# A change to a kernel

A Trainium2 kernel in raw Bass. Each change is traced through the code before it is run; then its result is given, and at the end why.

## The inputs

From the reference program:

~~~python
D_MODEL = 1024
BATCH = 1
SEQ = 256
DEPTH = 1
MIX_WIDTH = D_MODEL
CONV_CH = MIX_WIDTH // 2
RWKV_CH = MIX_WIDTH - CONV_CH
RWKV_HEAD = 64
RWKV_HEADS = RWKV_CH // RWKV_HEAD
CONV_WIDTH = 31
LORA_W = 64
LORA_A = 64
LORA_G = 128
RWKV_PROJ = 3 * RWKV_CH + LORA_W + LORA_A + LORA_G
IN_PROJ = 2 * CONV_CH + RWKV_PROJ
RWKV_SPLITS = [RWKV_CH, 2 * RWKV_CH, 3 * RWKV_CH, 3 * RWKV_CH + LORA_W, 3 * RWKV_CH + LORA_W + LORA_A]
PEER_HEADS = 8
PEER_NKEYS = 128
PEER_EXPERTS = PEER_NKEYS * PEER_NKEYS
PEER_DQ = 256
PEER_TOPK = 16
PEER_CHUNK = 128
RMS_EPS = 1e-6
LN_EPS = 1e-5
GN_EPS = 64e-5
F32 = jnp.float32
HEAD_DIM = 128
DSA_HEADS = 4
MOBA_HEADS = 4
IDX_HEADS = 8
IDX_DIM = 64
DSA_TOPK_MAX = 256
MOBA_BLOCK = 256
MOBA_TOPK = 3
D_FF = -(-8 * D_MODEL // 768) * 256
ROPE_THETA = 10000.0
EPS = 1e-6
NEG = -1e30
DSA_Q_BLOCK = 128
MOBA_Q_BLOCK = 32
DSA_W = DSA_HEADS * HEAD_DIM
MOBA_W = MOBA_HEADS * HEAD_DIM
IN_W = sum(IN_SIZES)
N_MOD = 6
def setup_inputs(seed=0):
    out = dict(first_inputs(seed))
    for name, value in second_inputs(seed + 1).items():
        if name != "x":
            out[name + "_2"] = value
    return out
def setup_inputs(seed=0):
    import zlib
    import numpy as np
    out = dict(_drawn_inputs(seed))
    spreads = {}
    factors = {'norm_mix_g': 4.509,
     'conv_dw_b': 5.268,
     'conv_ln_w': 6.759,
     'conv_ln_b': 6.914,
     'rwkv_w2': 2.905,
     'rwkv_a0': 4.147,
     'rwkv_k_k': 3.416,
     'rwkv_k_a': 3.591,
     'rwkv_gn_w': 7.424,
     'rwkv_gn_b': 7.369,
     'norm_ffn_g': 8.0,
     'g_mix_norm_2': 5.077,
     'g_ffn_norm_2': 4.07,
     'g_q_dsa_2': 8.0,
     'g_k_dsa_2': 8.0,
     'g_q_moba_2': 8.0,
     'g_k_moba_2': 8.0}
    for name, (base, spread) in spreads.items():
        noise = np.random.default_rng([zlib.crc32(name.encode()), seed]).standard_normal(out[name].shape)
        drawn = base * np.exp(spread * noise) if base else spread * noise
        out[name] = __import__('jax').numpy.asarray(drawn.astype(out[name].dtype))
    for name, factor in factors.items():
        out[name] = (out[name] * factor).astype(out[name].dtype)
    return out
~~~

## The kernel

This version passes the check below. Parts that the changes do not touch are left out, as marked.

~~~python
from contextlib import ExitStack
import numpy as np
import concourse.bass as bass
from concourse import mybir
ALU = mybir.AluOpType
ACT = mybir.ActivationFunctionType
F32 = mybir.dt.float32
U32 = mybir.dt.uint32
F32R = mybir.dt.float32r
AX_X = mybir.AxisListType.X
P = 128
D = 1024
KT = D // P
T = 256
TT = T // P
CH = 512
# ... lines 17 to 21 left out
HEADS, NKEYS, TOPK = 8, 128, 16
NSEL = HEADS * TOPK
DSA_TOPK = 64
FF = 2816
FT = FF // P
HD = 128
NEG = -1e30
TAKEN = -3e38
RMS_EPS, LN_EPS, GN_EPS = 1e-6, 1e-5, 64e-5
RING = 4
# ... lines 32 to 50 left out
SLOTS = {}
# ... lines 52 to 55 left out
    SLOTS[_name] = (_n, _w)
    _n += _w
NSLOTS = _n
W2 = [SLOTS["w_in2"][0] + i for i in (0, 1, 2, 4, 5, 7, 8, 9, 11, 12, 15, 16)]
# ... lines 60 to 102 left out
def build(nc, xT_in, vecs_in, consts_in, slots_in, experts_in, out):
    with ExitStack() as ctx:
        def sb(name, shape, dt=F32):
            return ctx.enter_context(nc.sbuf_tensor(name, shape, dt))
        def sem(name):
            return ctx.enter_context(nc.semaphore(name))
        psum = [ctx.enter_context(nc.psum_tensor(f"bank{i}", [P, 512], F32)) for i in range(8)]
# ... lines 110 to 112 left out
        uT = sb("uT", [P, KT, T])
        mixT = sb("mixT", [P, KT, T])
# ... lines 115 to 144 left out
        ident, ones, bones = cst("ident"), cst("ones"), cst("bones")
        slot_loaded = [sem(f"slot_loaded{i}") for i in range(RING)]
        slot_used = [sem(f"slot_used{i}") for i in range(RING)]
        def slot(n, width=512, kts=KT, rounded=False):
            return (ring_r if rounded else ring)[:, n % RING, 0:kts * width].rearrange("p (k n) -> p k n", k=kts)
        def wait_slot(eng, n):
            eng.wait_ge(slot_loaded[n % RING], 16 * (n // RING + 1))
# ... lines 152 to 159 left out
        def after(name, part=None):
# ... lines 161 to 178 left out
        GV = [(0, [SLOTS["ada"][0] + j for j in range(4)]), (0, [SLOTS["ada_b"][0] + j for j in range(4)]),
# ... lines 180 to 235 left out
        FIRST_DOT = 16
# ... lines 237 to 247 left out
        def add_bias(dve, first, last):
            dve.wait_ge(dots_done, last)
            cols = slice(FIRST_DOT + first, FIRST_DOT + last)
            return dve.tensor_tensor(mod2[:, cols], mod2[:, cols], vcol("b_mod_2", FIRST_DOT + first, last - first), ALU.add)
# ... lines 252 to 313 left out
        PLAIN = 2
# ... lines 315 to 330 left out
            def _(sp):
                sp.dma_start(vec[:], vecs_in).then_inc(vec_ready, 16)
                load_slots(sp, 0, 1)
                sp.dma_start(con[:], consts_in).then_inc(con_ready, 16)
                sp.dma_start(xT[:], xT_in).then_inc(x_ready, 16)
                load_slots(sp, 1, after("ada"))
# ... lines 337 to 349 left out
            def _(pe):
                pe.wait_ge(c_ready, 2)
                pe_mod(pe, 0, 0, 2)
                pe.wait_ge(con_ready, 16)
                pe_sum_squares(pe)
                pe_mod(pe, 0, 2, KT)
                pe_mod_cols(pe, 0)
# ... lines 357 to 374 left out
        split_hi, split_lo, split_xhi, split_xlo = (sem("split_" + x) for x in ("hi", "lo", "xhi", "xlo"))
# ... lines 376 to 401 left out
            def act_prime(self, act, first=0, last=3):
                for i in range(first, last):
                    self.act_hi(act, i)
            def dve_prime(self, dve, first=0, last=3):
                for i in range(first, last):
                    self.dve_lo(dve, i)
# ... lines 408 to 425 left out
            def dve_lo(self, dve, i):
                if i < len(self.pieces):
                    dve.wait_ge(self.hi_made, self.base + i + 1)
                    dve.tensor_tensor(self.weights(i, True), self.weights(i), self.part(i),
                                      ALU.subtract).then_inc(self.lo_made, 1)
# ... lines 431 to 453 left out
        LEAD = 3
# ... lines 455 to 479 left out
            def _(sp):
                load_slots(sp, after("ada"), after("w_in_b"))
            @block.gpsimd
            def _(pool):
                pool.memset(pB[:, :, 0:1], 0.0).then_inc(in_zero, 1)
                pool.memset(ypad[:, :, 0:TAPS - 1], 0.0).then_inc(in_zero, 1)
                pool.memset(ypad[:, :, PAD - 2:PAD], 0.0).then_inc(in_zero, 1)
                pool.memset(dec[:, :, :, 0:1], 1.0).then_inc(in_zero, 1)
# ... lines 488 to 700 left out
        rc_mm, rc_ev, rc_copy, rc_y, rc_var, rc_sd = (sem(f"rc_{x}") for x in ("mm", "ev", "copy", "y", "var", "sd"))
        HEAD = (slice(0, 64), slice(64, 128))
        SBANKS = 5
# ... lines 704 to 728 left out
        def tiles4(bank, n=C):
# ... lines 730 to 732 left out
            def _(sp):
                for b in range(4):
                    for a, at, first, last in TAP_AT[b]:
                        for s in range(4):
                            sp.dma_start(a[32 * s:32 * s + 32, at:at + WIDE * (last - first)].rearrange(
                                "p (c x) -> p c x", x=WIDE), ypad[32 * b:32 * b + 32, first:last, s:s + WIDE]
                                         ).then_inc(cv_loaded, 16)
                load_slots(sp, after("w_in_b"), after("ada_b"))
# ... lines 741 to 1030 left out
        def residual_split(tag, name, tiles, kts, rhs, at, width=512, **how):
# ... lines 1032 to 1034 left out
        def residual_block(tag, name, tiles, rhs, gates, load, at, width=512, kts=KT, buffers=6, x_split=None,
# ... lines 1036 to 1039 left out
            mm = sp3.mm
            with nc.Block() as block:
                @block.sync
                def _(sp):
                    if early_rows:
                        for j in range(4):
                            sp.dma_start(early[:, j, :], slots_in[EARLY_ROWS + j]).then_inc(early_loaded[j], 16)
                        sp.wait_ge(split_xlo, sp3.xbase + KT // 2)
                        sp.dma_start(mixT[:, :, :].rearrange("p a t -> p (a t)"), slots_in[KEYS_AT][:, 0:2 * HEADS * NKEYS]
                                     ).then_inc(keys_loaded, 16)
                    load_slots(sp, *load)
                @block.tensor
                def _(pe):
                    for i in range(len(tiles)):
                        sp3.pe_products(pe, i, psum[i][:, 0:T], wait_x=squares,
                                        late=last_parts if i == 0 else ()).then_inc(mm, 1)
                    if squares:
                        pe_sum_rest(pe)
# ... lines 1058 to 1160 left out
        PLAIN = 2
# ... lines 1162 to 1178 left out
        with nc.Block() as block:
            @block.sync
            def _(sp):
                load_slots(sp, after("w_out"), SLOTS["w_in2"][0])
                last = NROW - 1
                sp.wait_ge(row_loaded[last % GRING], 16 * (last // GRING + 1))
                load_slots(sp, SLOTS["w_in2"][0], after("w_q"))
# ... lines 1186 to 1200 left out
            def _(pe):
# ... lines 1202 to 1206 left out
                def scores(h):
# ... lines 1208 to 1296 left out
            def _(act):
# ... lines 1298 to 1303 left out
                def squares(tt, first=0, last=KT):
                    for k in range(first, last):
                        act.wait_ge(px_out, KT * tt + k + 1)
                        act.activation(uT[:, k, half_tile(tt)], xT[:, k, half_tile(tt)], ACT.Square,
                                       scale=D ** -0.5).then_inc(px_sq, 1)
                    for k in range(max(first, GSQ_DVE), last):
                        act.activation(gsq[:, k, half_tile(tt)], xT[:, k, half_tile(tt)], ACT.Square,
                                       scale=fgsq[:, k:k + 1]).then_inc(px_gsqa, 1)
# ... lines 1312 to 1365 left out
            def _(dve):
# ... lines 1367 to 1492 left out
                for h in range(HEADS):
                    for tt in range(TT):
                        for k in range(TOPK):
                            r, n = row_of(h, tt, k), tt * TOPK + k
                            dve.wait_ge(row_loaded[r % GRING], 16 * (r // GRING + 1))
                            dve.tensor_tensor_reduce(rows[:, r % GRING, 0:D], rows[:, r % GRING, 0:D], utok[:, tt, :],
                                                     1.0, 0.0, ALU.mult, ALU.add, hdot[:, r:r + 1]).then_inc(dotted, 1)
# ... lines 1500 to 1550 left out
        qk = area(0, 16, T)
        qki = area(4096, 5, T)
        vtok = area(5376, 2, TT, CH)
        sgate = area(7424, 2 * KT, T)
        wi = area(11520, TT, HEADS)
        IDX_SCALE = (8 ** -0.5) * (64 ** -0.5)
# ... lines 1557 to 1572 stand in the diff
                    buffers=4, x_at=17696)
# ... lines 1574 to 1580 stand in the diff
            act.copy(whi[:, k, :], slot(n)[:, k, :]).then_inc(tok_hi, 1)
        def dve_token(dve, s, half):
            n, k = W2[s], slice(4 * half, 4 * half + 4)
            dve.wait_ge(tok_hi, 2 * TOKENS.index(s) + half + 1)
            dve.tensor_tensor(slot(n, rounded=True)[:, k, :], slot(n)[:, k, :], whi[:, k, :],
                              ALU.subtract).then_inc(tok_lo, 1)
        cos, sin = (rope[:, 0:T], rope[:, 512:512 + T]), (rope[:, T:512], rope[:, 512 + T:1024])
        causal = rope[:, 1024:1536].rearrange("p (t s) -> p t s", t=TT)
        rot = (rope[:, 1536:1664], rope[:, 1664:1792])
# ... lines 1590 to 1627 stand in the diff
                sp.dma_start(rope, slots_in[ROPE_AT][:, 0:1792]).then_inc(rope_loaded, 16)
                load_slots(sp, after("w_q"), after("w_in2"))
            @block.tensor
# ... lines 1631 to 1647 stand in the diff
                    for j in range(2):
                        ins = pe.matmul(bank[:, j * T:(j + 1) * T], ones, rs[:, p % 4, j, :], start=True, stop=True)
                    ins.then_inc(hr["mm"], 1)
                def flips(p):
                    bank = aux_bank("flip", p)
# ... lines 1653 to 1659 stand in the diff
                    ins.then_inc(hr["mm"], 1)
                def index_scores(j):
                    tt, h = j // HEADS, j % HEADS
                    half = slice(64 * (h % 2), 64 * (h % 2) + 64)
                    bank = aux_bank("score", j)
# ... lines 1665 to 1698 stand in the diff
                        flips(FLIP_AFTER[n])
# ... lines 1700 to 1705 stand in the diff
                            pe.wait_ge(wide_out, 1)
                        pe.matmul(psum[7][:, :], ones, wide[:, 512 * (n - 2):512 * (n - 1)], start=True,
                                  stop=True).then_inc(wide_mm, 1)
            @block.scalar
            def _(act):
                def squares(p):
                    act.wait_ge(i2_ev, LAST_OF[p] + 1)
                    if p >= 4:
# ... lines 1714 to 1756 stand in the diff
                def normalize(p):
                    dve.wait_ge(hr["rec"], p + 1)
                    for j in range(2):
# ... lines 1760 to 1770 stand in the diff
                    v(dve.tensor_tensor(x, x, cos[which].unsqueeze(1).to_broadcast(size), ALU.mult))
                    dve.wait_ge(hr["read"], TURNS.index(p) + 1)
                    dve.tensor_tensor(x, x, turned[:, 0:n, :], ALU.add).then_inc(hr["fin"], 1)
                    dve.wait_ge(hr["fin"], TURNS.index(p) + 1)
                def accumulate(j):
                    tt, h = j // HEADS, j % HEADS
                    dve.wait_ge(ix_relu, j + 1)
                    if h:
                        dve.wait_ge(ix_acc, j)
                    dst = score[:, tt, 0:width[tt]]
                    prev = causal[:, tt, 0:width[tt]] if h == 0 else dst
                    dve.scalar_tensor_tensor(dst, relu[:, j % 4, 0:width[tt]], wi[:, tt, h:h + 1], prev,
                                             ALU.mult, ALU.add).then_inc(ix_acc, 1)
                def top_round(r):
                    for op in range(2):
                        for tt in range(TT):
                            src = score if r == 0 else left
                            if r == 0 and op == 0:
                                dve.wait_ge(ix_acc, TT * HEADS)
                            else:
                                dve.wait_ge(ix_top, 4 * r + 2 * op + tt - 1)
                            if op == 0:
                                ins = dve.max(max8[:, tt, :], src[:, tt, 0:width[tt]])
                            else:
# ... lines 1795 to 1800 stand in the diff
                                             ALU.mult, ALU.mult)
                for half in range(2):
                    dve.tensor_tensor(wide[:, 512 * half:512 * half + 512].rearrange("p (a b) -> p a b", a=4),
                                      ident.unsqueeze(1).to_broadcast([P, 4, P]),
# ... lines 1805 to 1820 stand in the diff
                        turn(TURN_AT[n])
# ... lines 1822 to 1930 stand in the diff
            @block.sync
            def _(sp):
                load_slots(sp, after("w_in2"), after("w_br"))
            @block.tensor
            def _(pe):
                for n in range(16):
                    if n >= 8:
                        pe.wait_ge(br_ev, n - 7)
                    wbr.pe_products(pe, n, psum[n % 8][:, 0:T], 4 * (n // 8)).then_inc(br_mm, 1)
            @block.scalar
            def _(act):
                wbr.act_x(act)
                for n in range(LEAD, 16):
# ... lines 1944 to 1952 stand in the diff
            @block.vector
            def _(dve):
                s0 = SLOTS["w_br"][0]
                wbr.dve_x(dve)
                for n in range(16):
                    b, m = n // 8, n % 8
                    wbr.dve_lo(dve, n + LEAD)
                    if n in (3, 5, 7):
                        o2.dve_prime(dve, (n - 3) // 2, (n - 1) // 2)
                    dve.wait_ge(br_mm, n + 1)
# ... lines 1963 to 1968 stand in the diff
                    if b:
                        dve.wait_ge(br_ev, n + 1)
                        dve.tensor_tensor(merged[:, m, :], merged[:, m, :], dst, ALU.add).then_inc(br_t, 1)
# ... lines 1972 to 1977 left out
        gu_mm, gu_act, gu_ev = sem("gu_mm"), sem("gu_act"), sem("gu_ev")
# ... lines 1979 to 1983 left out
        ff_hi = sem("ff_hi")
# ... lines 1985 to 1990 left out
        with nc.Block() as block:
            @block.sync
            def _(sp):
                load_slots(sp, after("mod_late"), after("w_gu"))
            @block.tensor
            def _(pe):
                keep_busy(pe, 8)
                pe.wait_ge(split_lo, wgu.base + LEAD)
                for k in range(KT):
                    pe.wait_ge(split_xlo, wgu.xbase + k + 1)
                    for n in range(LEAD):
                        hi, lo, dst = wgu.part(n), wgu.weights(n, True), psum[n][:, 0:T]
# ... lines 2003 to 2007 left out
                for n in range(LEAD, 4 * NGU):
# ... lines 2009 to 2014 left out
                    wgu.pe_products(pe, n, psum[n % 8][:, 0:T], wait_x=False).then_inc(gu_mm, 1)
            @block.scalar
            def _(act):
                ffn2_norm.act_rstd(act)
                for k in range(KT):
                    act.wait_ge(nm_n, KT * ffn2_norm.n + k + 1)
                    act.activation(wgu.xh[:, k, :], uT[:, k, :], ACT.Identity,
                                   bias=ffn2_norm.shifts[:, k:k + 1]).then_inc(split_xhi, 1)
# ... lines 2023 to 2035 left out
            def _(dve):
# ... lines 2037 to 2048 left out
                for m in range(4 * NGU):
# ... lines 2050 to 2058 left out
                    if j >= 2:
# ... lines 2060 to 2063 left out
                        if j == 3:
                            dve.sem_inc(slot_used[GU[s] % RING], 1)
# ... lines 2066 to 2071 left out
        out_done = sem("out_done")
        with nc.Block() as block:
            @block.sync
            def _(sp):
                sp.dma_start(out, xT[:]).then_inc(out_done, 16)
                sp.wait_ge(out_done, 16)
STOP = None
def kernel(**inputs):
# ... lines 2080 to 2082 left out
    def cols(a):
# ... lines 2084 to 2086 left out
    def tiles(n, a):
        k = a.shape[0] // P
        slots[n, :, 0:k * a.shape[1]] = a.reshape(k, P, -1).transpose(1, 0, 2).reshape(P, -1)
    def fill(name, a, width=512):
# ... lines 2091 to 2103 left out
    wi = w["w_in"][0]
    order = [8 + i for i in ORDER_IN] + [4, 5, 6, 7, 0, 1, 2, 3]
    wi = np.concatenate([wi[:, i * P:(i + 1) * P] for i in order] + [np.zeros((D, 2 * P), np.float32)], axis=1)
# ... lines 2107 to 2115 left out
    slots[s, :, CH:2 * CH] = w["rwkv_g2"][0]
    fill("w_out", w["w_out"][0])
    fill("w_q", w["peer_w_q"][0])
# ... lines 2119 to 2130 stand in the diff
    tiles(SLOTS["w_br"][0] + 1, w["w_br_moba_2"][0])
    fill("w_out2", w["w_out_2"][0])
    gu = w["w_gate_up_2"][0]
# ... lines 2134 to 2148 left out
~~~

## The check

Each version is built for the chip and then run in the instruction-level simulator with its race detector on. The run must end, and the outputs must be finite and agree with the reference within bounds. A version can fail by a data race, a semaphore race, a deadlock, NaN or inf, wrong values, a read of memory that it has not written, or a refusal by the build. The simulator fills memory that was never written with NaN and refuses most reads of bytes that still belong to an earlier tile.

## Change 1, to the kernel above

~~~diff
--- before.py
+++ after.py
@@ -1557,16 +1557,16 @@
         full = slice(0, P)
         def item(kind, s, col, dst, func=ACT.Copy, scale=1.0):
             return kind, s, col, dst, func, scale
-        items = [item("feat", 0, i * P, qk[:, i, :]) for i in range(4)]
-        items += [item("feat", 1, i * P, qk[:, 4 + i, :]) for i in range(4)]
+        items = [item("feat", 0, i * P, qki[:, i, :]) for i in range(4)]
+        items += [item("feat", 1, 0, qki[:, 4, :])]
+        items += [item("weight", 1, tt, wi[:, tt, :], scale=IDX_SCALE) for tt in range(TT)]
         items += [item("token", 2, tt, vtok[:, 0, tt, :]) for tt in range(TT)]
-        items += [item("feat", 3, i * P, qki[:, i, :]) for i in range(4)]
-        items += [item("feat", 4, 0, qki[:, 4, :])]
-        items += [item("weight", 4, tt, wi[:, tt, :], scale=IDX_SCALE) for tt in range(TT)]
-        items += [item("feat", 5, i * P, qk[:, 8 + i, :]) for i in range(4)]
-        items += [item("feat", 6, i * P, qk[:, 12 + i, :]) for i in range(4)]
-        items += [item("token", 7, tt, vtok[:, 1, tt, :]) for tt in range(TT)]
-        items += [item("feat", 8 + i // 4, (i % 4) * P, sgate[:, i, :], ACT.Sigmoid) for i in range(16)]
+        items += [item("feat", 3, i * P, qk[:, i, :]) for i in range(4)]
+        items += [item("token", 4, tt, vtok[:, 1, tt, :]) for tt in range(TT)]
+        items += [item("feat", 5, i * P, qk[:, 4 + i, :]) for i in range(4)]
+        items += [item("feat", 6, i * P, qk[:, 8 + i, :]) for i in range(4)]
+        items += [item("feat", 7, i * P, qk[:, 12 + i, :]) for i in range(4)]
+        items += [item("feat", 8 + i // 4, (i % 4) * P, sgate[:, i, :]) for i in range(16)]
         i2_mm, i2_ev = sem("i2_mm"), sem("i2_ev")
         i2_feat = [n for n, it in enumerate(items) if it[0] == "feat"]
         wi2 = Split([(W2[items[n][1]], 512, items[n][2], n) for n in i2_feat[PLAIN:]], KT, uT, 11552, i2_mm,
@@ -1574,7 +1574,7 @@
         whi = area(21792, KT, CH, rounded=True)
         rope, rope_loaded = area(25900, 1792), sem("rope_loaded")
         tok_hi, tok_lo = sem("tok_hi"), sem("tok_lo")
-        TOKENS = (2, 7)
+        TOKENS = (2, 4)
         def act_token(act, s, half):
             n, k = W2[s], slice(4 * half, 4 * half + 4)
             wait_slot(act, n)
@@ -1590,38 +1590,59 @@
         NPAIR, NQI = 8, 3
         rs = area(15648, 4, 2, T)
         turned = mixT[:, 2:4, :]
-        maskd, relu = area(15648, TT, T), area(16160, 4, T)
-        score, left, max8 = area(21792, TT, T), area(22304, TT, T), area(22816, TT, 8)
+        score, left, relu = uT[:, 0:2, :], uT[:, 2:4, :], uT[:, 4:8, :]
+        maskd, max8 = area(27692, TT, T), area(28204, TT, 8)
+        NI = 16
+        nmax, psm, rsm = area(28220, NI), area(28236, NI), area(28252, NI)
+        sm, pT = area(21792, 4, T), area(4096, 2, T)
         width = [P * (tt + 1) for tt in range(TT)]
         hr = {x: sem("hr_" + x) for x in ("mm", "sq", "ln", "rec", "nrm", "read", "fin")}
+        at = {x: sem("at_" + x) for x in ("s", "sm", "max", "exp", "rec", "p", "t", "pT", "o", "oT")}
         ix_relu, ix_acc, ix_top = sem("ix_relu"), sem("ix_acc"), sem("ix_top")
+        gate_ready, mask_ready = sem("gate_ready"), sem("mask_ready")
         gains2 = ("g_q_dsa_2", "g_k_dsa_2", "g_q_moba_2", "g_k_moba_2")
         NITEM = len(items)
-        LAST_OF = [1 + 2 * p if p < 4 else 10 + 2 * p for p in range(NPAIR)]
-        SUM_AFTER = {2: 0, 4: 1, 6: 2, 8: 3, 19: 4, 21: 5, 23: 6, 25: 7}
-        ROOT_AFTER = {3: 0, 5: 1, 7: 2, 9: 3, 20: 4, 22: 5, 24: 6, 26: 7}
-        NORM_AT = {5: 0, 7: 1, 9: 2, 11: 3, 21: 4, 23: 5, 25: 6, 27: 7}
-        FLIP_AFTER = {6: 0, 8: 1, 10: 2, 12: 3, 14: 8, 15: 9, 16: 10, 22: 4, 24: 5, 26: 6, 28: 7}
-        TURN_AT = {8: 0, 9: 1, 11: 2, 13: 3, 16: 8, 17: 9, 19: 10, 24: 4, 26: 5, 27: 6, 29: 7}
+        LAST_OF = [10, 12, 16, 18, 20, 22, 24, 26]
+        SUM_AFTER = {LAST_OF[p] + 1: p for p in range(NPAIR)}
+        ROOT_AFTER = {LAST_OF[p] + 2: p for p in range(NPAIR)}
+        NORM_AT = {LAST_OF[p] + 3: p for p in range(NPAIR)}
+        FLIP_AFTER = {2: 8, 4: 9, 6: 10, 14: 0, 16: 1, 20: 2, 22: 3, 24: 4, 26: 5, 28: 6, 30: 7}
+        TURN_AT = {4: 8, 6: 9, 8: 10, 16: 0, 18: 1, 22: 2, 24: 3, 26: 4, 28: 5, 30: 6, 32: 7}
         TURNS = [TURN_AT[t] for t in sorted(TURN_AT)]
-        DOTS = {5: (0, 1), 6: (1, 2), 8: (2, 4), 12: (4, 6), 13: (6, 8), 22: (8, 10), 25: (10, 12), 29: (12, 13),
-                30: (13, 14), 31: (14, 15), 32: (15, 16), 33: (16, 17), 34: (17, 18), 35: (18, 19), 36: (19, 20)}
-        FIRST_SCORE = 29
-        AUX = {}
-        for n in range(NITEM):
+        QI_EVICTED = {8: 2, 9: 4, 10: 5}
+        DOTS = {5: (0, 1), 6: (1, 2), 7: (2, 3), 9: (3, 4), 10: (4, 6), 11: (6, 8)}
+        DOTS.update({29 + j: (8 + j, 9 + j) for j in range(12)})
+        FIRST_SCORE, FIRST_ROUND, FIRST_UNIT = 9, 18, 25
+        AUX_BANK, NAUX = 3, 5
+        NSLICE = FIRST_UNIT + NI + 3
+        AUX, HR = {}, {}
+        for n in range(NSLICE):
             for key, table in (("sum", SUM_AFTER), ("flip", FLIP_AFTER)):
                 if n in table:
+                    HR[key, table[n]] = len(HR)
                     AUX[key, table[n]] = len(AUX)
             if FIRST_SCORE <= n < FIRST_SCORE + HEADS:
                 for j in (2 * (n - FIRST_SCORE), 2 * (n - FIRST_SCORE) + 1):
+                    HR["score", j] = len(HR)
                     AUX["score", j] = len(AUX)
+            for key, u in (("logit", n - FIRST_UNIT), ("turn", n - FIRST_UNIT - 2), ("value", n - FIRST_UNIT - 3)):
+                if 0 <= u < NI:
+                    AUX[key, u] = len(AUX)
         AUX_KEY = list(AUX)
         assert TURNS == [x[1] for x in AUX_KEY if x[0] == "flip"]
+        def aux(kind, j):
+            return psum[AUX_BANK + AUX[kind, j] % NAUX]
         def pair(p):
             if p >= NPAIR:
                 g = 2 * (p - NPAIR)
                 return qki[:, g:min(g + 2, 5), :]
             return qk[:, 2 * p:2 * p + 2, :]
+        def what(u):
+            b, h, tt = u // 8, u // 2 % 4, u % 2
+            return b, h, tt, width[tt]
+        wbr = Split([(SLOTS["w_br"][0] + n // 8, D, (n % 8) * P, n) for n in range(16)], 4, uT, 22816, sem("br_mm"),
+                    x_at=17696)
+        br_mm = wbr.mm
         with nc.Block() as block:
             @block.sync
             def _(sp):
@@ -1631,17 +1652,23 @@
             def _(pe):
                 def aux_bank(kind, j):
                     m = AUX[kind, j]
-                    if m == 3:
+                    if m == 4:
                         pe.wait_ge(wide_out, 2)
-                    if m >= 4:
-                        old, i = AUX_KEY[m - 4]
+                    if m >= NAUX:
+                        old, i = AUX_KEY[m - NAUX]
                         if old == "sum":
                             pe.wait_ge(hr["ln"], i + 1)
                         elif old == "flip":
                             pe.wait_ge(hr["read"], TURNS.index(i) + 1)
+                        elif old == "score":
+                            pe.wait_ge(ix_relu, i + 1)
+                        elif old == "logit":
+                            pe.wait_ge(at["sm"], i + 1)
+                        elif old == "turn":
+                            pe.wait_ge(at["pT"], i + 1)
                         else:
-                            pe.wait_ge(ix_relu, i + 1)
-                    return psum[4 + m % 4]
+                            pe.wait_ge(at["oT"], i + 1)
+                    return aux(kind, j)
                 def sums(p):
                     bank = aux_bank("sum", p)
                     pe.wait_ge(hr["sq"], p + 1)
@@ -1653,7 +1680,7 @@
                     if p < NPAIR:
                         pe.wait_ge(hr["nrm"], 2 * p + 2)
                     else:
-                        pe.wait_ge(i2_ev, 15)
+                        pe.wait_ge(i2_ev, QI_EVICTED[p])
                     x = pair(p)
                     for j in range(x.shape[1]):
                         ins = pe.matmul(bank[:, j * T:(j + 1) * T], rot[p // NPAIR], x[:, j, :], start=True, stop=True)
@@ -1665,34 +1692,55 @@
                     pe.wait_ge(hr["fin"], TURNS.index(NPAIR + NQI - 1) + 1)
                     pe.matmul(bank[:, 0:width[tt]], qki[half, h // 2, tt * P:(tt + 1) * P], qki[half, 4, 0:width[tt]],
                               start=True, stop=True).then_inc(hr["mm"], 1)
+                def logits(u):
+                    b, h, tt, w = what(u)
+                    bank = aux_bank("logit", u)
+                    pe.wait_ge(hr["fin"], TURNS.index(4 * b + 2 + h // 2) + 1)
+                    pe.matmul(bank[:, 0:w], qk[:, 8 * b + h, tt * P:(tt + 1) * P], qk[:, 8 * b + 4 + h, 0:w],
+                              start=True, stop=True).then_inc(at["s"], 1)
+                def shares_turned(u):
+                    b, h, tt, w = what(u)
+                    bank = aux_bank("turn", u)
+                    pe.wait_ge(at["p"], u + 1)
+                    for st_ in range(tt + 1):
+                        ins = pe.transpose(bank[:, st_ * P:(st_ + 1) * P], sm[:, u % 4, st_ * P:(st_ + 1) * P], ident)
+                    ins.then_inc(at["t"], 1)
+                def values(u):
+                    b, h, tt, w = what(u)
+                    bank = aux_bank("value", u)
+                    pe.wait_ge(at["pT"], u + 1)
+                    for st_ in range(tt + 1):
+                        ins = pe.matmul(bank[:, 0:P], vtok[:, b, st_, h * HD:(h + 1) * HD],
+                                        pT[:, u % 2, st_ * P:(st_ + 1) * P], start=(st_ == 0), stop=(st_ == tt))
+                    ins.then_inc(at["o"], 1)
                 keep_busy(pe, 8)
                 plain_pieces(pe, W2[0], i2_mm)
                 pe.wait_ge(rope_loaded, 16)
-                for n, (kind, s, col, *_) in enumerate(items):
-                    if n < PLAIN:
-                        continue
-                    if items[n - 1][1] != s:
-                        wait_slot(pe, W2[s])
-                    if n >= 4:
-                        pe.wait_ge(i2_ev, n - 3)
-                    bank, w = psum[n % 4], slot(W2[s])
-                    cols = slice(col * P, (col + 1) * P)
-                    if kind == "feat":
-                        ins = wi2.pe_products(pe, i2_feat.index(n) - PLAIN, bank[:, 0:T])
-                    elif kind == "weight":
-                        for k in range(KT):
-                            ins = pe.matmul(bank[:, 0:HEADS], uT[:, k, cols], w[:, k, P:P + HEADS],
-                                            start=(k == 0), stop=(k == KT - 1))
-                    else:
-                        for k in range(KT):
-                            if k % 4 == 0:
-                                pe.wait_ge(tok_lo, 2 * TOKENS.index(s) + k // 4 + 1)
-                            xh, xl = wi2.xh[:, k, cols], wi2.xl[:, k, cols]
-                            pe.matmul(bank[:, :], xh, whi[:, k, :], start=(k == 0), stop=False)
-                            pe.matmul(bank[:, :], xl, whi[:, k, :], start=False, stop=False)
-                            ins = pe.matmul(bank[:, :], xh, slot(W2[s], rounded=True)[:, k, :], start=False,
-                                            stop=(k == KT - 1))
-                    ins.then_inc(i2_mm, 1)
+                for n in range(PLAIN, NSLICE):
+                    if n < NITEM:
+                        kind, s, col, *_ = items[n]
+                        if items[n - 1][1] != s:
+                            wait_slot(pe, W2[s])
+                        if n >= 3:
+                            pe.wait_ge(i2_ev, n - 2)
+                        bank, w = psum[n % 3], slot(W2[s])
+                        cols = slice(col * P, (col + 1) * P)
+                        if kind == "feat":
+                            ins = wi2.pe_products(pe, i2_feat.index(n) - PLAIN, bank[:, 0:T])
+                        elif kind == "weight":
+                            for k in range(KT):
+                                ins = pe.matmul(bank[:, 0:HEADS], uT[:, k, cols], w[:, k, P:P + HEADS],
+                                                start=(k == 0), stop=(k == KT - 1))
+                        else:
+                            for k in range(KT):
+                                if k % 4 == 0:
+                                    pe.wait_ge(tok_lo, 2 * TOKENS.index(s) + k // 4 + 1)
+                                xh, xl = wi2.xh[:, k, cols], wi2.xl[:, k, cols]
+                                pe.matmul(bank[:, :], xh, whi[:, k, :], start=(k == 0), stop=False)
+                                pe.matmul(bank[:, :], xl, whi[:, k, :], start=False, stop=False)
+                                ins = pe.matmul(bank[:, :], xh, slot(W2[s], rounded=True)[:, k, :], start=False,
+                                                stop=(k == KT - 1))
+                        ins.then_inc(i2_mm, 1)
                     if n in SUM_AFTER:
                         sums(SUM_AFTER[n])
                     if n in FLIP_AFTER:
@@ -1700,6 +1748,13 @@
                     if FIRST_SCORE <= n < FIRST_SCORE + HEADS:
                         index_scores(2 * (n - FIRST_SCORE))
                         index_scores(2 * (n - FIRST_SCORE) + 1)
+                    u = n - FIRST_UNIT
+                    if 0 <= u < NI:
+                        logits(u)
+                    if 0 <= u - 2 < NI:
+                        shares_turned(u - 2)
+                    if 0 <= u - 3 < NI:
+                        values(u - 3)
                     if n in (2, 3):
                         pe.wait_ge(wide_ready, n - 1)
                         if n == 3:
@@ -1714,43 +1769,71 @@
                         act.wait_ge(hr["nrm"], 2 * p - 6)
                     act.activation(rs[:, p % 4], pair(p), ACT.Square).then_inc(hr["sq"], 1)
                 def roots_of(p):
-                    m = AUX["sum", p]
-                    act.wait_ge(hr["mm"], m + 1)
-                    act.activation(rs[:, p % 4], psum[4 + m % 4][:, :].rearrange("p (j t) -> p j t", j=2), ACT.Ln,
+                    act.wait_ge(hr["mm"], HR["sum", p] + 1)
+                    act.activation(rs[:, p % 4], aux("sum", p)[:, :].rearrange("p (j t) -> p j t", j=2), ACT.Ln,
                                    bias=epsc[:, 0:1], scale=1.0 / HD).then_inc(hr["ln"], 1)
                     act.wait_ge(hr["ln"], p + 1)
                     act.activation(rs[:, p % 4], rs[:, p % 4], ACT.Exp, scale=-0.5).then_inc(hr["rec"], 1)
                 def positive(j):
-                    tt, m = j // HEADS, AUX["score", j]
-                    act.wait_ge(hr["mm"], m + 1)
+                    tt = j // HEADS
+                    act.wait_ge(hr["mm"], HR["score", j] + 1)
                     if j >= 4:
                         act.wait_ge(ix_acc, j - 3)
-                    act.activation(relu[:, j % 4, 0:width[tt]], psum[4 + m % 4][:, 0:width[tt]], ACT.Relu).then_inc(ix_relu, 1)
+                    act.activation(relu[:, j % 4, 0:width[tt]], aux("score", j)[:, 0:width[tt]],
+                                   ACT.Relu).then_inc(ix_relu, 1)
+                def exponents(u):
+                    w = what(u)[3]
+                    act.wait_ge(at["max"], u + 1)
+                    act.activation(sm[:, u % 4, 0:w], sm[:, u % 4, 0:w], ACT.Exp, bias=nmax[:, u:u + 1],
+                                   accum_out=psm[:, u:u + 1]).then_inc(at["exp"], 1)
+                def shares_out(u):
+                    w = what(u)[3]
+                    act.wait_ge(at["t"], u + 1)
+                    if u >= 2:
+                        act.wait_ge(at["o"], u - 1)
+                    act.copy(pT[:, u % 2, 0:w], aux("turn", u)[:, 0:w]).then_inc(at["pT"], 1)
+                def values_out(u):
+                    b, h, tt, w = what(u)
+                    act.wait_ge(at["o"], u + 1)
+                    act.copy(uT[:, 4 * b + h, tt * P:(tt + 1) * P], aux("value", u)[:, 0:P]).then_inc(at["oT"], 1)
                 mix2_norm.act(act, wi2, rooted=True, late=True)
-                for n, (kind, s, col, dst, func, scale) in enumerate(items):
-                    if n >= PLAIN and n + LEAD in i2_feat:
+                for n in range(NSLICE + 1):
+                    if PLAIN <= n and n + LEAD in i2_feat:
                         wi2.act_hi(act, i2_feat.index(n + LEAD) - PLAIN)
-                    act.wait_ge(i2_mm, n + 1)
-                    if n == NITEM - 1 or items[n + 1][1] != s:
-                        act.sem_inc(slot_used[W2[s] % RING], 1)
-                    of = {"feat": T, "token": CH, "weight": HEADS}[kind]
-                    act.activation(dst, psum[n % 4][:, 0:of], func, scale=scale).then_inc(i2_ev, 1)
+                    u = n - FIRST_UNIT
+                    if 0 <= u - 1 < NI:
+                        exponents(u - 1)
+                    if 0 <= u - 3 < NI:
+                        shares_out(u - 3)
+                    if 0 <= u - 4 < NI:
+                        values_out(u - 4)
+                    if n < NITEM:
+                        kind, s, col, dst, func, scale = items[n]
+                        act.wait_ge(i2_mm, n + 1)
+                        if n == NITEM - 1 or items[n + 1][1] != s:
+                            act.sem_inc(slot_used[W2[s] % RING], 1)
+                        of = {"feat": T, "token": CH, "weight": HEADS}[kind]
+                        act.activation(dst, psum[n % 3][:, 0:of], func, scale=scale).then_inc(i2_ev, 1)
                     if n in LAST_OF:
                         squares(LAST_OF.index(n))
                     if n in ROOT_AFTER:
                         roots_of(ROOT_AFTER[n])
-                    if n in (1, 3):
-                        act_token(act, 2, n // 2)
+                    if n in (1, 2):
+                        act_token(act, 2, n - 1)
                     if n in (2, 3):
                         act.wait_ge(wide_mm, n - 1)
                         act.copy(wide[:, 512 * (n - 2):512 * (n - 1)], psum[7][:, :]).then_inc(wide_out, 1)
-                    if n == 18:
-                        act.copy(uT[:, 0:4, :], mixT[:, 4:8, :])
-                    if n in (19, 20):
-                        act_token(act, 7, n - 19)
+                    if n in (9, 10):
+                        act_token(act, 4, n - 9)
                     if FIRST_SCORE < n <= FIRST_SCORE + HEADS:
                         positive(2 * (n - FIRST_SCORE) - 2)
                         positive(2 * (n - FIRST_SCORE) - 1)
+                    if 40 <= n < 43:
+                        wbr.act_prime(act, n - 40, n - 39)
+                    if n == NITEM:
+                        act.wait_ge(i2_ev, NITEM)
+                        act.activation(sgate[:, 0:8, :], sgate[:, 0:8, :], ACT.Sigmoid).then_inc(gate_ready, 1)
+                act.activation(sgate[:, 8:16, :], sgate[:, 8:16, :], ACT.Sigmoid).then_inc(gate_ready, 1)
             @block.vector
             def _(dve):
                 v = chain("v", dve, seq_v)
@@ -1760,11 +1843,11 @@
                         dve.scalar_tensor_tensor(qk[:, 2 * p + j, :], qk[:, 2 * p + j, :], vcol(gains2[p // 2]),
                                                  rs[:, p % 4, j, :], ALU.mult, ALU.mult).then_inc(hr["nrm"], 1)
                 def turn(p):
-                    m, x, which = AUX["flip", p], pair(p), p // NPAIR
+                    x, which = pair(p), p // NPAIR
                     n = x.shape[1]
                     size = [P, n, T]
-                    dve.wait_ge(hr["mm"], m + 1)
-                    dve.tensor_tensor(turned[:, 0:n, :], psum[4 + m % 4][:, 0:n * T].rearrange("p (j t) -> p j t", j=n),
+                    dve.wait_ge(hr["mm"], HR["flip", p] + 1)
+                    dve.tensor_tensor(turned[:, 0:n, :], aux("flip", p)[:, 0:n * T].rearrange("p (j t) -> p j t", j=n),
                                       sin[which].unsqueeze(1).to_broadcast(size), ALU.mult).then_inc(hr["read"], 1)
                     if p < NPAIR:
                         dve.wait_ge(hr["nrm"], 2 * p + 2)
@@ -1795,6 +1878,32 @@
                                 ins = dve.match_replace(left[:, tt, 0:width[tt]], max8[:, tt, :],
                                                         src[:, tt, 0:width[tt]], TAKEN)
                             ins.then_inc(ix_top, 1)
+                def selection():
+                    dve.wait_ge(ix_top, 4 * (DSA_TOPK // 8))
+                    for tt in range(TT):
+                        w = slice(0, width[tt])
+                        v(dve.tensor_scalar(maskd[:, tt, w], left[:, tt, w], TAKEN / 2, NEG, ALU.is_gt, ALU.mult))
+                        dve.tensor_tensor(maskd[:, tt, w], maskd[:, tt, w], causal[:, tt, w], ALU.add).then_inc(mask_ready, 1)
+                def largest(u):
+                    b, h, tt, w = what(u)
+                    dve.wait_ge(at["s"], u + 1)
+                    if u == 0:
+                        dve.wait_ge(mask_ready, TT)
+                    if u >= 4:
+                        dve.wait_ge(at["t"], u - 3)
+                    mask = (causal if b else maskd)[:, tt, 0:w]
+                    dve.scalar_tensor_tensor(sm[:, u % 4, 0:w], aux("logit", u)[:, 0:w], HD ** -0.5, mask,
+                                             ALU.mult, ALU.add).then_inc(at["sm"], 1)
+                    dve.wait_ge(at["sm"], u + 1)
+                    dve.tensor_reduce(nmax[:, u:u + 1], sm[:, u % 4, 0:w], AX_X, ALU.max,
+                                      negate=True).then_inc(at["max"], 1)
+                def normal_shares(u):
+                    w = what(u)[3]
+                    dve.wait_ge(at["exp"], u + 1)
+                    dve.reciprocal(rsm[:, u:u + 1], psm[:, u:u + 1]).then_inc(at["rec"], 1)
+                    dve.wait_ge(at["rec"], u + 1)
+                    dve.tensor_scalar(sm[:, u % 4, 0:w], sm[:, u % 4, 0:w], rsm[:, u:u + 1], None,
+                                      ALU.mult).then_inc(at["p"], 1)
                 mix2_norm.dve(dve, wi2, late=True)
                 for k in range(KT):
                     dve.scalar_tensor_tensor(xT[:, k, :], xT[:, k, :], vcol("final_g", k), roots[:, 0, :],
@@ -1805,16 +1914,21 @@
                                       csil[:, 1, 4 * half:4 * half + 4, 0].unsqueeze(2).to_broadcast([P, 4, P]),
                                       ALU.mult).then_inc(wide_ready, 1)
                 dve.wait_ge(rope_loaded, 16)
-                for n in range(NITEM):
+                for n in range(NSLICE):
+                    if PLAIN <= n and n + LEAD in i2_feat:
+                        wi2.dve_lo(dve, i2_feat.index(n + LEAD) - PLAIN)
+                    u = n - FIRST_UNIT
+                    if 0 <= u - 2 < NI:
+                        normal_shares(u - 2)
+                    if 0 <= u - 1 < NI:
+                        largest(u - 1)
                     if n in DOTS:
                         dve.wait_ge(wide_out, 2)
                         mod_dots(dve, *DOTS[n])
-                    if n >= PLAIN and n + LEAD in i2_feat:
-                        wi2.dve_lo(dve, i2_feat.index(n + LEAD) - PLAIN)
-                    if n in (4, 6):
-                        dve_token(dve, 2, n // 6)
-                    if n in (21, 23):
-                        dve_token(dve, 7, n // 23)
+                    if n in (3, 4):
+                        dve_token(dve, 2, n - 3)
+                    if n in (10, 11):
+                        dve_token(dve, 4, n - 10)
                     if n in NORM_AT:
                         normalize(NORM_AT[n])
                     if n in TURN_AT:
@@ -1822,109 +1936,18 @@
                     if FIRST_SCORE < n <= FIRST_SCORE + HEADS:
                         accumulate(2 * (n - FIRST_SCORE) - 2)
                         accumulate(2 * (n - FIRST_SCORE) - 1)
-                    if n == 38:
-                        v(add_bias(dve, 0, 16))
-                    if n > FIRST_SCORE + HEADS:
-                        top_round(n - FIRST_SCORE - HEADS - 1)
-                for r in range(NITEM - FIRST_SCORE - HEADS - 1, DSA_TOPK // 8):
-                    top_round(r)
-                dve.wait_ge(ix_top, 4 * (DSA_TOPK // 8))
-                for tt in range(TT):
-                    w = slice(0, width[tt])
-                    v(dve.tensor_scalar(maskd[:, tt, w], left[:, tt, w], TAKEN / 2, NEG, ALU.is_gt, ALU.mult))
-                    v(dve.tensor_tensor(maskd[:, tt, w], maskd[:, tt, w], causal[:, tt, w], ALU.add))
-        if STOP == "idx":
+                    if FIRST_ROUND <= n < FIRST_ROUND + DSA_TOPK // 8:
+                        top_round(n - FIRST_ROUND)
+                        if n == FIRST_ROUND + DSA_TOPK // 8 - 1:
+                            selection()
+                    if 40 <= n < 43:
+                        wbr.dve_prime(dve, n - 40, n - 39)
+                v(add_bias(dve, 0, 16))
+        if STOP == "attn":
             return
         merged = area(15648, KT, T)
-        gated = area(17696, 4, T)
-        br_mm, br_ev, br_t = sem("br_mm"), sem("br_ev"), sem("br_t")
-        wbr = Split([(SLOTS["w_br"][0] + n // 8, D, (n % 8) * P, n) for n in range(16)], 4, mixT, 19840, br_mm)
-        NI = 16
-        sm = area(18224, 4, T)
-        pT = area(19248, 2, T)
-        nmax, psm, rsm = area(19760, NI), area(19776, NI), area(19792, NI)
-        at = {x: sem("at_" + x) for x in ("s", "sm", "max", "exp", "rec", "p", "t", "pT", "o", "oT")}
-        def what(n):
-            b, h, tt = 1 - n // 8, n // 2 % 4, n % 2
-            return b, h, tt, width[tt]
-        with nc.Block() as block:
-            @block.tensor
-            def _(pe):
-                def scores(n):
-                    b, h, tt, w = what(n)
-                    if n >= 3:
-                        pe.wait_ge(at["sm"], n - 2)
-                    pe.matmul(psum[n % 3][:, 0:w], qk[:, 8 * b + h, tt * P:(tt + 1) * P], qk[:, 8 * b + 4 + h, 0:w],
-                              start=True, stop=True).then_inc(at["s"], 1)
-                def flips(n):
-                    b, h, tt, w = what(n)
-                    pe.wait_ge(at["p"], n + 1)
-                    if n >= 2:
-                        pe.wait_ge(at["pT"], n - 1)
-                    for st_ in range(tt + 1):
-                        ins = pe.transpose(psum[4 + n % 2][:, st_ * P:(st_ + 1) * P],
-                                           sm[:, n % 4, st_ * P:(st_ + 1) * P], ident)
-                    ins.then_inc(at["t"], 1)
-                def values(n):
-                    b, h, tt, w = what(n)
-                    pe.wait_ge(at["pT"], n + 1)
-                    if n >= 2:
-                        pe.wait_ge(at["oT"], n - 1)
-                    for st_ in range(tt + 1):
-                        ins = pe.matmul(psum[6 + n % 2][:, 0:P], vtok[:, b, st_, h * HD:(h + 1) * HD],
-                                        pT[:, n % 2, st_ * P:(st_ + 1) * P], start=(st_ == 0), stop=(st_ == tt))
-                    ins.then_inc(at["o"], 1)
-                for n in range(NI + 3):
-                    if n < NI:
-                        scores(n)
-                    if 2 <= n < NI + 2:
-                        flips(n - 2)
-                    if n >= 3:
-                        values(n - 3)
-            @block.vector
-            def _(dve):
-                for n in range(NI + 1):
-                    if n < NI:
-                        b, h, tt, w = what(n)
-                        dve.wait_ge(at["s"], n + 1)
-                        if n >= 4:
-                            dve.wait_ge(at["t"], n - 3)
-                        mask = (causal if b else maskd)[:, tt, 0:w]
-                        dve.scalar_tensor_tensor(sm[:, n % 4, 0:w], psum[n % 3][:, 0:w], HD ** -0.5, mask,
-                                                 ALU.mult, ALU.add).then_inc(at["sm"], 1)
-                        dve.wait_ge(at["sm"], n + 1)
-                        dve.tensor_reduce(nmax[:, n:n + 1], sm[:, n % 4, 0:w], AX_X, ALU.max,
-                                          negate=True).then_inc(at["max"], 1)
-                    if n:
-                        m, w = n - 1, what(n - 1)[3]
-                        dve.wait_ge(at["exp"], m + 1)
-                        dve.reciprocal(rsm[:, m:m + 1], psm[:, m:m + 1]).then_inc(at["rec"], 1)
-                        dve.wait_ge(at["rec"], m + 1)
-                        dve.tensor_scalar(sm[:, m % 4, 0:w], sm[:, m % 4, 0:w], rsm[:, m:m + 1], None,
-                                          ALU.mult).then_inc(at["p"], 1)
-                wbr.dve_prime(dve)
-            @block.scalar
-            def _(act):
-                for n in range(NI + 3):
-                    if n < NI:
-                        b, h, tt, w = what(n)
-                        act.wait_ge(at["max"], n + 1)
-                        act.activation(sm[:, n % 4, 0:w], sm[:, n % 4, 0:w], ACT.Exp, bias=nmax[:, n:n + 1],
-                                       accum_out=psm[:, n:n + 1]).then_inc(at["exp"], 1)
-                    if 2 <= n < NI + 2:
-                        m, w = n - 2, what(n - 2)[3]
-                        act.wait_ge(at["t"], m + 1)
-                        if m >= 2:
-                            act.wait_ge(at["o"], m - 1)
-                        act.copy(pT[:, m % 2, 0:w], psum[4 + m % 2][:, 0:w]).then_inc(at["pT"], 1)
-                    if n >= 3:
-                        b, h, tt, w = what(n - 3)
-                        act.wait_ge(at["o"], n - 2)
-                        act.copy(mixT[:, 4 * b + h, tt * P:(tt + 1) * P], psum[6 + (n - 3) % 2][:, 0:P]).then_inc(at["oT"], 1)
-                    if 13 <= n < 16:
-                        wbr.act_prime(act, n - 13, n - 12)
-        if STOP == "attn":
-            return
+        gated = area(5376, 4, T)
+        br_ev, br_t = sem("br_ev"), sem("br_t")
         o2 = residual_split("o2", "w_out2", eight, KT, merged, 0, buffers=5, x_at=11552,
                             own=(sem("o2_hi"), sem("o2_lo")))
         with nc.Block() as block:
@@ -1944,9 +1967,6 @@
                     wbr.act_hi(act, n)
                     if n in (5, 7, 9):
                         o2.act_prime(act, (n - 5) // 2, (n - 3) // 2)
-                    if n == 11:
-                        act.wait_ge(split_xlo, wbr.xbase + KT // 2)
-                        act.copy(mixT[:, 4:8, :], uT[:, 0:4, :])
                 for k in range(0, KT - 2, 2):
                     act.wait_ge(br_t, k + 2)
                     o2.act_x_pair(act, k)
@@ -1963,6 +1983,8 @@
                     if m == 7:
                         dve.sem_inc(slot_used[(s0 + b) % RING], 1)
                     dst = gated[:, m % 4, :] if b else merged[:, m, :]
+                    if m == 0:
+                        dve.wait_ge(gate_ready, b + 1)
                     if b and m >= 4:
                         dve.wait_ge(br_t, m - 3)
                     dve.tensor_tensor(dst, psum[n % 8][:, 0:T], sgate[:, n, :], ALU.mult).then_inc(br_ev, 1)
@@ -2119,12 +2141,11 @@
     slots[KEYS_AT, :, 0:2048] = w["peer_sub_keys"][0].reshape(16, NKEYS, P).transpose(2, 0, 1).reshape(P, -1)
     wi = w["w_in_2"][0]
     s = SLOTS["w_in2"][0]
-    for j in range(4):
-        tiles(W2[j], wi[:, j * 512:(j + 1) * 512])
-    tiles(W2[4], np.concatenate([wi[:, 2048:2112], wi[:, 2048:2120],
+    for j, c in ((3, 0), (5, 512), (2, 1024), (0, 1536), (6, 2120), (7, 2632), (4, 3144), (8, 3656), (9, 4168),
+                 (10, 4680), (11, 5192)):
+        tiles(W2[j], wi[:, c:c + 512])
+    tiles(W2[1], np.concatenate([wi[:, 2048:2112], wi[:, 2048:2120],
                                         np.zeros((D, 376), np.float32)], axis=1))
-    for j in range(7):
-        tiles(W2[5 + j], wi[:, 2120 + j * 512:2120 + (j + 1) * 512])
     consts, rope = shape_constants()
     slots[ROPE_AT] = rope
     tiles(SLOTS["w_br"][0], w["w_br_dsa_2"][0])
~~~

### Trace

1. Hunks in order.
- Items: feature, weight and token items are reordered. The gates lose their Sigmoid at eviction.
- `TOKENS` becomes (2, 4).
- Areas: `score`, `left` and `relu` move into uT. `maskd` is at 27692, `max8` at 28204, the statistics at 28220, `sm` at 21792 and `pT` at 4096. Tables `HR`, `AUX` and `DOTS` are new, and wbr moves to 22816 with x at 17696.
- PE: item banks are 0 to 2 and aux banks 3 to 7. Attention is merged into the loop.
- ACT: attention stages, wbr prime and late sigmoids are added.
- DVE: `dve_lo` is placed first, then shares and maxima, then dots. The selection moves inside the loop.
- The attention block is removed. `gated` moves to 5376, and `gate_ready` waits are added.
- Host: w_in2 columns are permuted.

2. Items counted: s0 holds 0-3, s1 holds 4-6, s2 7-8, s3 9-12, s4 13-14, s5 15-18, s6 19-22, s7 23-26, and s8 to s11 hold 27-30, 31-34, 35-38, 39-42. NITEM is 43. The host columns agree: index queries at 1536 go to s0, index key and weights to s1, the DSA value at 1024 to s2, queries at 0 to s3, the MoBA value at 3144 to s4, the DSA key at 512 to s5. The layout closes.

3. Areas. qk is 0-4096, qki 4096-5376, vtok 5376-7424, sgate 7424-11520. The wi2 buffers are 11552-15648, rs 15648-17696, x parts 17696-21792, whi 21792-25888, rope 25900-27692. `sm` covers 21792-22816, inside whi. Is whi still live? Its last matmul is item 14. `sm` is first written by `largest(0)` at DVE n=26, behind `dve.wait_ge(at["s"], u + 1)` from a PE matmul at n=25, and matmuls complete in program order. Closed. `pT` overlaps qki 0-1. Its last reader is a score at PE n=16, and its first write waits for `at["t"]`. Closed. The end at 28268 floats cannot be compared with the size of the scratch tensor, whose line is left out.

4. uT. The weight items 5 and 6 read uT on PE. `relu` is first written at ACT n=10 behind a score matmul issued at n=9. `score` is written after `ix_relu`. `values_out(0)` overwrites uT tile 0 at n=29, after the chain `mask_ready` -> `at["sm"]` -> `at["o"]`, so selection has read `left` and `score`. Closed by `dve.wait_ge(mask_ready, TT)`.

5. Aux banks. Order: flips 8, 9, 10 are m=0, 1, 2, and scores 0, 1 are m=3, 4. m=4 is bank 3+4=7, the bank of the wide products, and `if m == 4: pe.wait_ge(wide_out, 2)` guards it. From m=5 each kind waits for its reader: `hr["ln"]`, `hr["read"]`, `ix_relu`, `at["sm"]`, `at["pT"]` or `at["oT"]`. `HR` counts only increments of `hr["mm"]`, so logits do not disturb it. Flip 8 reads qki 0-1 and waits i2_ev 2. Flip 9 waits 4 and flip 10 waits 5. Closed.

6. Logits. u=0 needs pair 2, turned at DVE n=22. u=4 needs pair 3 (n=24), u=8 pair 6 (n=30), u=12 pair 7 (n=32). PE is at n=25, 29, 33 and 37 for these, so each turn lies behind PE's position. Closed.

7. Slot ring. `W2` gives relative slots 0,1,2,4,5,7,8,9,11,12,15,16. The gaps are 3, 6, 10, 13, 14. `DOTS` covers 20 dots. Each dot takes 1024 inputs per partition and a slot has 4096 elements, so four dots per slot fill exactly five gap slots: dots 0-3 in 3, 4-7 in 6, 8-11 in 10, 12-15 in 13, 16-19 in 14. The bodies of `mod_dots` and `load_slots` are left out. This assignment follows from the counts, and RING=4 with `wait_slot`'s `n // RING + 1` fixes that slot n reuses slot n-4.

8. First trips. Slot 4 needs slot 0, released at ACT n=3, and is wanted by item 9's high part at ACT n=6. Slot 7 needs slot 3, released after dot 3 at DVE n=9, and is wanted at ACT n=12. SP gets past slot 6 when slot 2 is released at ACT n=8. Dot 4 at DVE n=10 needs slot 6, which is available. Slot 8 needs slot 4 (ACT 12) and is wanted at ACT 16. Slot 9 needs slot 5 (ACT 14) and is wanted at 20. Slot 11 needs slot 7 (ACT 18), wanted at 24. Slot 12 needs slot 8 (22), wanted at 28. All close.

9. Later trips. `DOTS.update({29 + j: (8 + j, 9 + j) for j in range(12)})` puts dot 8 at n=29, dot 9 at 30, dot 10 at 31 and dot 11 at 32. Slot 10 is therefore free only after DVE n=32's `mod_dots`. Slot 14 needs that release, and SP issues slot 14 before slot 15. Who wants slot 15? Item 35 is gate 8, s=10, `W2[10]` = slot 15. ACT forms its high part with `wi2.act_hi` at n=32, since 32+3=35, and must have slot 15 loaded.

10. Can DVE reach dot 11 without ACT's item 35? At DVE n=32 the first statement is `wi2.dve_lo(dve, i2_feat.index(n + LEAD) - PLAIN)`, again for item 35. It waits `dve.wait_ge(self.hi_made, self.base + i + 1)`, the increment from that very `act_hi`. `mod_dots(dve, *DOTS[n])` stands later in the same trip. The cycle: DVE waits for ACT's high part of item 35, ACT waits for slot 15, SP stands at slot 14 waiting for slot 10, and slot 10 waits for dot 11 on DVE behind `dve_lo`. The cycle depends on no timing. The removed order had dots 10 and 11 at n=25 and dots ahead of `dve_lo`, so slot 14 was freed seven trips earlier.

11. Could slot 15 be loaded ahead of slot 14? Its own predecessor, slot 11, is released at ACT n=30, but the loads are issued by one engine over a range. A DMA's semaphore waits sit on the issuing sequencer, as the Trainium skill's DMA page says ("DMA engines do not wait on semaphores"). A stalled wait for slot 14 thus holds back slot 15.

12. Remaining places. The wbr prime is at n=40-42, after wi2's last part at n=39, so the split counts stay ordered. Its hi buffers from 22816 lie in dead whi space. `gate_ready` reaches 1 after gates 0-7 and 2 after 8-15, and the merge waits for b+1 at m=0. `gated` at 5376 lies over vtok, dead by then. No earlier fault appears.

13. Ranking. The only fault found is the four-way wait at trip 32. It arises on every schedule, given four dots per slot and loads in slot order, both inferred from the counts because those bodies are left out. The forecast is a deadlock: ACT, DVE and SP stop at item 35's split.

Verdict before the run: it deadlocks (chance of passing: 14 in 100).

### Result

The version deadlocked.

~~~text
DeadlockException: Deadlock detected!
simulate(): machine quiescent with 8 timeline(s) still parked — deadlock:
  Core 0: ACT waits for SP, SP waits for DVE, DVE waits for ACT.
  Core 0: ACT is stuck at I-10443 (EventSemaphore, just before kernel.py:425): slot_loaded1 (Sem101) is 160 and must be >= 176. SP I-8613 (DMACopy, kernel.py:159) would add 16, but comes 1 instruction after I-8611, where SP is stuck; 6 more instructions would add to it.
  Core 0: SP is stuck at I-8611 (DMACopy, kernel.py:159): slot_used0 (Sem104) is 9 and must be >= 10. DVE I-10980 (EventSemaphore, just before kernel.py:1850) would add 1, but comes 8 instructions after I-10967, where DVE is stuck; 8 more instructions would add to it.
  Core 0: DVE is stuck at I-10967 (TensorTensor, kernel.py:429): split_hi (Sem134) is 71 and must be >= 72. ACT I-10444 (TensorCopy, kernel.py:425) would add 1, but comes 1 instruction after I-10443, where ACT is stuck; 75 more instructions would add to it.
  Core 0: PL is stuck at I-11132 (EventSemaphore): barrier_Pool_Activation_PE_DVE_SP_gather (Sem96) is 0 and must be >= 4. ACT I-11123 (Drain, just before kernel.py:409) would add 1, but comes 84 instructions after I-10443, where ACT is stuck; 23 more instructions would add to it.
  Core 0: PE is stuck at I-9684 (EventSemaphore, just before kernel.py:1706): hr_read (Sem220) is 10 and must be >= 11. DVE I-10982 (TensorTensor, kernel.py:1850) would add 1, but comes 9 instructions after I-10967, where DV
~~~

## Trying a fix

Step 10 found this cycle. ACT's `slot_loaded1` 160 of 176 is slot 15, SP's `slot_used0` 9 of 10 is slot 14 waiting for slot 10, and DVE's `split_hi` 71 of 72 precedes dot 11. Dots 8 to 11 must finish before trip 32.

~~~diff
--- before.py
+++ after.py
@@ -1612,5 +1612,5 @@
         QI_EVICTED = {8: 2, 9: 4, 10: 5}
         DOTS = {5: (0, 1), 6: (1, 2), 7: (2, 3), 9: (3, 4), 10: (4, 6), 11: (6, 8)}
-        DOTS.update({29 + j: (8 + j, 9 + j) for j in range(12)})
+        DOTS.update({25 + j: (8 + j, 9 + j) for j in range(12)})
         FIRST_SCORE, FIRST_ROUND, FIRST_UNIT = 9, 18, 25
         AUX_BANK, NAUX = 3, 5
~~~

Dot 11 moves to DVE n=28, so slots 14 and 15 no longer depend on item 35's split. Dots 12 to 15 at 29 to 32 need slot 13, whose predecessor slot 9 ACT frees at n=26; dots 16 to 19 need slot 14, freed at 28. The wbr prime's slot likely follows dot 15. The main risk is a later race or wrong value in the merged attention that the deadlock hid. Chance of passing: 77 in 100.

The patched version passed the check.

The run confirms that the cycle is gone and that the dots run safely four trips earlier, in simulation (not run on a chip). The patch cures the fault and keeps the merged attention. "Dots 8 to 11 must finish before trip 32" is too strict: `mod_dots` ahead of `wi2.dve_lo` inside the trip would also free the slot in time. "Slot 14, freed at 28" names the wrong slot: dot 11 frees slot 10 at n=28, and that lets slot 14 load. "The wbr prime's slot likely follows dot 15" guesses at left-out lines, and no run tested it alone.

## Why change 1 failed

The rule comes from the code and the message: a release that a load needs may not stand behind a wait which that load, or a later one on the same queue, must satisfy. The DMA page puts semaphore waits on the issuing sequencer, so a chip would hang too (not run). Before the change two things protected these lines: the dots stood ahead of `dve_lo` in each trip, and the last dot of the slot came well before the split that needed the later load.

The trace in hindsight. Steps 9 and 10 decided it, and the message confirms each link.

Step 13 is false in "four-way wait": the message and step 10 give three engines, ACT, SP and DVE. Step 10 is false in "slot 14 was freed seven trips earlier": slot 10 was freed, at n=25 instead of 32, which let slot 14 load. Step 3 is false in "Its last reader is a score at PE n=16": `index_scores` reads qki 0-1 only for heads 0 to 3, last at n=14, and the scores at n=16 read qki 3 and 4. The closing still holds. Step 1 is false in "Tables `HR`, `AUX` and `DOTS` are new": of the three only `HR` is new, since the removed lines already hold `AUX` and `DOTS`, whose contents change.

Step 7 rested on the left-out `mod_dots` and `load_slots`. The result bears out dot 11 as the release of slot 10, and slot 14 ahead of slot 15. The failure itself does not test dots 12 to 19, the logits u=8 and u=12 in step 6 or the closings in step 12. The patched version shares the lines of those steps and passed, but runs dots 8 to 19 four trips earlier.

To carry over. When work that releases ring slots is rescheduled, check for each release which later load on the same in-order queue it holds back, and that the releasing engine can reach it without first passing a wait that depends, directly or through another engine, on any of those loads.
